# A change to a kernel

A Trainium2 kernel in raw Bass. Each change is traced through the code before it is run; then its result is given, and at the end why.

## The inputs

From the reference program:

~~~python
D_MODEL = 1024
BATCH = 1
SEQ = 512
DEPTH = 1
CHUNK = 64
QBLK = 128
N_MIXERS = 4
N_MEM = 256
ATT_HEADS = 16
ATT_HD = D_MODEL // ATT_HEADS
ML_HEADS = 4
ML_DK = D_MODEL // 2 // ML_HEADS
ML_DV = D_MODEL // ML_HEADS
GLA_HEADS = 4
GLA_DK = D_MODEL // 2 // GLA_HEADS
GLA_DV = D_MODEL // GLA_HEADS
GLA_RANK = 16
GLA_TAU = 16.0
XA_HEADS = 4
XA_HD = D_MODEL // XA_HEADS
D_FF = 2816
CONV_W = 3
DN_ALPHA = (2.0 * DEPTH) ** 0.25
DN_BETA = (8.0 * DEPTH) ** -0.25
LN_EPS = 1e-5
RMS_EPS = 1e-6
FOX_F_BIAS = 2.0
ML_F_BIAS = 3.0
SB_IN = 3 * D_MODEL
FOX_IN = 3 * D_MODEL + ATT_HEADS
ML_WIDTHS = [ML_HEADS * ML_DK, ML_HEADS * ML_DK, ML_HEADS * ML_DV, ML_HEADS * ML_DV, ML_HEADS, ML_HEADS]
GLA_WIDTHS = [GLA_HEADS * GLA_DK, GLA_HEADS * GLA_DK, GLA_HEADS * GLA_DV, GLA_HEADS * GLA_DV, GLA_RANK]
F32 = jnp.float32
DEPTH_2 = 2
N_A = DEPTH_2 // 2
N_B = DEPTH_2 - N_A
EPS = 1e-6
D_FF_2 = ((8 * D_MODEL + 3 * 256 - 1) // (3 * 256)) * 256
SSM_EXPAND = 2
CONV_W_2 = 4
def setup_inputs(seed=0):
    out = dict(first_inputs(seed))
    for name, value in second_inputs(seed + 1).items():
        if name != "x":
            out[name + "_2"] = value
    return out
def setup_inputs(seed=0):
    import zlib
    import numpy as np
    out = dict(_drawn_inputs(seed))
    spreads = {}
    factors = {'ffn_conv_b': 3.667, 'cmp_pos_k_2': 7.18}
    for name, (base, spread) in spreads.items():
        noise = np.random.default_rng([zlib.crc32(name.encode()), seed]).standard_normal(out[name].shape)
        drawn = base * np.exp(spread * noise) if base else spread * noise
        out[name] = __import__('jax').numpy.asarray(drawn.astype(out[name].dtype))
    for name, factor in factors.items():
        out[name] = (out[name] * factor).astype(out[name].dtype)
    return out
~~~

## The kernel

This version passes the check below. Parts that the changes do not touch are left out, as marked.

~~~python
from contextlib import ExitStack, contextmanager
import numpy as np
import concourse.bass as bass
from concourse import mybir
F32 = mybir.dt.float32
F32R = mybir.dt.float32r
BF16 = mybir.dt.bfloat16
ALU = mybir.AluOpType
ACT = mybir.ActivationFunctionType
AX = mybir.AxisListType
P = 128
SEQ, D = 512, 1024
TB = SEQ // P
KC = D // P
# ... lines 15 to 21 left out
HD, ROT = 64, 16
KV, QG = 4, 4
N_CMP, CMP = 31, 32
ALPHA = 2.0 ** 0.25
NEG = -1.0e30
LN_EPS = 1e-5
SOFTPLUS_MAX = 40.0
class Turns:
    def __init__(self):
        self.seen, self.turn, self.step = {}, None, {}
    def __call__(self, sem, n=1):
        self.seen[sem.name] = self.seen.get(sem.name, 0) + n
# ... lines 34 to 40 left out
    def loop(self, eng, count, steps):
        before = dict(self.seen)
        self.step = {s.name: n for s, n in steps.items()}
        with eng.Fori(0, count) as turn:
            self.turn = turn
            yield turn
            self.turn = None
        grown = {k: v - before.get(k, 0) for k, v in self.seen.items() if v != before.get(k, 0)}
        assert grown == {k: v for k, v in self.step.items() if v}, f"a turn waits for {grown}, given {self.step}"
        for k, v in grown.items():
            self.seen[k] = before.get(k, 0) + v * count
        self.step = {}
# ... lines 53 to 69 left out
    for half in range(2):
# ... lines 71 to 78 left out
def rotary_tables():
    half = ROT // 2
# ... lines 81 to 90 left out
def compressed_masks():
    t = np.arange(SEQ).reshape(TB, P).T[:, :, None]
    c = np.arange(CMP)[None, None, :]
    mask = np.where((16 * c + 31 <= t) & (c < N_CMP), 0.0, NEG).astype(np.float32)
    same = (np.arange(P)[:, None] // CMP == np.arange(4)[None, :]).astype(np.float32)
    return np.concatenate([mask.reshape(P, TB * CMP), same], axis=1)
def param_rows(a):
# ... lines 98 to 109 left out
    for tile, entries in enumerate(plan):
        row = 0
        for name, src in entries:
            yield tile, row, name, src
            row += src.shape[0]
# ... lines 115 to 121 stand in the diff
DONE0 = 1
PAIRS0 = 2
TURNED0 = 4
# ... lines 125 to 127 left out
def build(nc, a, out):
    ctx = ExitStack()
    def sem(name):
        return ctx.enter_context(nc.semaphore(name))
    LINE = 512
    top = [33 * LINE]
    def place(name, shape, dt=F32, at=None):
        size = int(np.prod(shape[1:])) * (2 if dt == BF16 else 4)
        offset = top[0] if at is None else at
        if at is None:
            top[0] += -(-size // 32) * 32
        return nc.alloc_sbuf_tensor_at(name, shape, dt, offset=offset)
# ... lines 140 to 143 left out
    acth = place("acth", [P, KC, SEQ], F32R)
    actl = place("actl", [P, KC, SEQ], F32R)
    h = place("h", [P, TB, D])
    ident = place("ident", [P, P])
    ident_b = place("ident_b", [P, P], BF16)
# ... lines 149 to 157 stand in the diff
    causal6 = place("causal6", [P, 6 * P])
    COLS = top[0]
    cols = place("cols", [P, 4 * P])
# ... lines 161 to 166 left out
    c_silu = place("c_silu", [P, KC])
    modv = place("modv", [P, N_MOD])
    gains = place("gains", [P, 5, KC])
# ... lines 170 to 175 stand in the diff
    arena_end = 229368
    assert ARENA + 2 * FC * SEQ * 4 <= arena_end, (ARENA, arena_end)
    hid_h = place("hid_h", [P, FC, SEQ], F32R, at=ARENA)
    hid_l = place("hid_l", [P, FC, SEQ], F32R, at=ARENA + FC * SEQ * 4)
    o = ARENA
# ... lines 181 to 193 stand in the diff
    mraw = place("mraw", [P, 2, KC, 256], at=o); o += 16384
    macc = place("macc", [P, 6, 256], at=o); o += 6144
    macc2 = place("macc2", [P, 2, 256], at=o); o += 2048
# ... lines 197 to 201 left out
    gate_diag = place("gate_diag", [P, KC, P], at=WIDE)
# ... lines 203 to 287 left out
    T_STRIPS = {3: 0, 2: 512, 0: 896, 1: 1024}
# ... lines 289 to 292 left out
    ps = ctx.enter_context(nc.psum_tensor("ps", [P, 8, 512], F32))
# ... lines 294 to 297 left out
    bank_free = sem("bank_free")
    params = sem("params")
# ... lines 300 to 307 left out
    set_up = sem("set_up")
    dve_step = sem("dve_step")
    act_step = sem("act_step")
    h_sum = sem("h_sum")
    norm_moments = sem("norm_moments")
    norm_root = sem("norm_root")
    moments = sem("moments")
# ... lines 315 to 321 stand in the diff
    sp_ready = sem("sp_ready")
    logw_ready = sem("logw_ready")
    w_ready = sem("w_ready")
    o_ready = sem("o_ready")
    o_free = sem("o_free")
# ... lines 327 to 424 left out
    C_SCB, C_SNORM = 216, 240
# ... lines 426 to 428 left out
    def feature_units(w, c0):
        v = w.rearrange("(k p) c -> p k c", p=P)
        return lambda i: v[:, :, bass.ds(c0 + 256 * i, 256)]
# ... lines 432 to 440 stand in the diff
    def _(sp_q):
        turns = Turns()
        parity = [0]
# ... lines 444 to 450 left out
        def feature_loads(pairs, w, c0):
            with turns.loop(sp_q, pairs, {unit_ready: 2}) as i:
                for u in range(2):
                    load(feature_units(w, c0)(2 * i + u))
        def token_loads(halves, w, c0, kc=KC):
            units = -(-kc // 4)
            with turns.loop(sp_q, halves, {unit_ready: units}) as i:
# ... lines 458 to 513 left out
    def _(pe):
        turns = Turns()
# ... lines 516 to 576 left out
        def mod_columns(units):
            for u in range(units):
                pe.wait_ge(mod_acc, MODS + turns(mod_acc))
                for j in range(2):
                    last = nc.tensor.matmul(ps[:, 6, 2 * u + j:2 * u + j + 1], macc[:, u, P * j:P * j + P], ones_c[:],
                                            start=True, stop=True, skip_group_check=True)
            last.then_inc(mod_cols, 1)
        def to_features(src, blocks=TB, chunks=KC, ready=None):
            for t in range(blocks):
                if ready is not None:
# ... lines 587 to 590 left out
                for j in range(chunks // 4):
                    pe.wait_ge(turned_free, turns(turned_free))
                    bank = 4 + (t * (chunks // 4) + j) % 4
                    for c in range(4):
                        last = nc.tensor.transpose(ps[:, bank, P * c:P * c + P],
# ... lines 596 to 640 stand in the diff
            def head_scores(hd):
                for t in range(TB):
                    bank = 2 * (hd % 2) + t // 2
                    if t % 2 == 0 and hd >= 2:
                        pe.wait_ge(probs, 4 * (hd - 1))
                    for c in range(2):
                        last = nc.tensor.matmul(ps[:, bank, MEM * (t % 2):MEM * (t % 2) + MEM],
                                                qx[:, 2 * hd + c, P * t:P * t + P], kx[:, 2 * hd + c, :],
                                                start=t % 2 == 0 and c == 0, stop=c == 1, skip_group_check=True)
# ... lines 650 to 772 left out
        def compressed_weights():
            for side in range(2):
                half = slice(HD * side, HD * side + HD)
                for tb in range(TB):
                    for c in range(KC):
                        c0 = CMP * (KC * (tb % 2) + c)
# ... lines 779 to 790 left out
        def nsa_attention():
            def job_scores(n, g):
                hd, w = query_head(n), n % 2
                for tb in T_STRIPS:
                    if n:
                        pe.wait_ge(n_exps, turns(n_exps))
                    for part, k in enumerate((kdup_l, kdup_h)):
                        nc.tensor.matmul(ps[:, tb, 0:P * tb + P], q_st[:, hd, P * tb:P * tb + P],
                                         k[:, KV * w + g, 0:P * tb + P], start=part == 0, stop=False,
                                         skip_group_check=True)
                    nc.tensor.matmul(ps[:, tb, P * tb:P * tb + P], ident_b[:], causal_b[:], start=False, stop=True,
                                     skip_group_check=True).then_inc(n_scores, 1)
            def job_outputs(n):
                hd, w, pair = query_head(n), n % 2, n // 4
# ... lines 805 to 815 left out
            with turns.loop(pe, KV, {q_in[0]: 64, q_in[1]: 64, v_in: 2, n_exps: 32, n_diag: 8, n_lo: 24,
# ... lines 817 to 819 left out
                for n in range(2 * QG):
# ... lines 821 to 836 left out
                    for r, blocks in enumerate(ROUNDS):
                        if r == 2:
                            pe.wait_ge(n_lo, turns.turn * 24 + turns.seen.get("n_lo", 0) + 1)
                        for b, (sb, tb) in enumerate(blocks):
                            off = T_STRIPS[tb] + P * sb
# ... lines 842 to 855 left out
        def dt_and_sums():
# ... lines 857 to 874 left out
            for t in range(2):
                last = nc.tensor.matmul(ps[:, 5, P:P + SSM_H], ones, dta[:, t, :], start=t == 0, stop=t == 1,
                                        skip_group_check=True)
            last.then_inc(acs_ready, 1)
        def scan():
            segs = [(0, 0, 256), (1, 256, 128), (2, 384, 256), (3, 640, 128)]
            def sum_rows(hd):
                bank = 6 + hd % 2
                for ch in range(2):
                    for b in range(2):
                        last = nc.tensor.matmul(ps[:, bank, 256 * ch + P * b:256 * ch + 256],
                                                dtag[:, 2 * ch + b, hd:hd + 1].to_broadcast([P, P]),
                                                causal6[:, 0:256 - P * b], start=ch == 0 and b == 0, stop=b == 1,
                                                skip_group_check=True)
                last.then_inc(acs_rows, 1)
            pe.wait_ge(acs_out, 1)
            with turns.loop(pe, SSM_G, {group_in: 3, heads_staged: 2, xdt_ready: 1, cb_out: 1, decay_arg: 8, mixed: 8,
# ... lines 892 to 894 left out
                for ch in range(2):
                    for b in range(2):
                        nc.tensor.matmul(ps[:, 6 + ch, 256 * b:256 * b + 256 - P * b],
                                         bst[:, 256 * ch + P * b:256 * ch + P * b + P],
                                         cst[:, 256 * ch + P * b:256 * ch + 256], start=b == 0, stop=True,
                                         skip_group_check=True)
# ... lines 901 to 910 left out
                for hd in range(HPG):
                    pe.wait_ge(mixed, turns(mixed))
                    w = decay[:, hd % 2, :]
                    for t in range(TB):
                        for b in range(t % 2 + 1):
                            key, off, _ = segs[t - t % 2 + b]
                            q0 = off + (P * (t % 2) if b == 0 else 0)
                            last = nc.tensor.matmul(ps[:, t, 64 * hd:64 * hd + 64], w[:, q0:q0 + P],
                                                    xdt[:, key, 64 * hd:64 * hd + 64],
                                                    start=hd == 0 and b == 0, stop=b == t % 2,
                                                    skip_group_check=True)
# ... lines 922 to 935 left out
        feature_pairs(4, acth, actl, mods=QK_MODS)
        token_pairs(2, acth, actl, mods=4)
# ... lines 938 to 944 left out
        token_pairs(2, acth, actl, mods=4, free=h_sum)
# ... lines 946 to 948 left out
        feature_pairs(2, acth, actl, mods=4)
        cross_attention()
        token_pairs(2, acth, actl, mods=4, free=h_sum)
# ... lines 952 to 959 left out
        feature_pairs(4, acth, actl, free=conv_done, after=turn_chunks, extra=tok_steps)
        feature_pairs(1, acth, actl, free=conv_done, after=turn_chunks, extra=tok_steps)
        feature_pairs(1, acth, actl, free=conv_done)
# ... lines 963 to 989 left out
        token_pairs(2, acth, actl, free=branch_out)
# ... lines 991 to 993 left out
    def _(act):
        turns = Turns()
        def split(slot):
            act.wait_ge(raw_full[slot], turns(raw_full[slot], 16))
            nc.scalar.activation(whi[:, slot, :], raw[:, slot, :], ACT.Copy).then_inc(hi_ready, 1)
        PAIR = {marks: 4, raw_full[0]: 16, raw_full[1]: 16}
        def feature_copies(pairs, dst, scale=1.0, n=SEQ):
            with turns.loop(act, pairs, PAIR) as i:
                for u in range(2):
                    for j in range(2):
                        act.wait_ge(marks, turns(marks))
                        nc.scalar.activation(dst[:, 4 * i + 2 * u + j, 0:n], ps[:, 2 * u + j, 0:n], ACT.Copy,
                                             scale=scale).then_inc(bank_free, 1)
# ... lines 1007 to 1021 left out
        def modulated_block(hi, t, gain, shift, chunks=KC):
            for j in range(chunks // 4):
# ... lines 1024 to 1029 left out
                else:
                    act.wait_ge(turned_free, TURNED0 + turns(turned_free) - 2)
                    for c in range(4):
                        cc = 4 * j + c
                        last = nc.scalar.activation(temporary[:, P * c:P * c + P],
                                                    ps[:, 4 + r % 4, P * c:P * c + P], ACT.Identity,
                                                    scale=gain(cc), bias=shift(cc) if shift else 0.0)
                    last.then_inc(act_step, 1)
                    act.wait_ge(act_step, turns(act_step))
                nc.scalar.activation(hi[:, 4 * j:4 * j + 4, P * t:P * t + P],
                                     temporary.rearrange("p (c q) -> p c q", c=4), ACT.Copy).then_inc(turned_hi, 1)
# ... lines 1041 to 1043 left out
        def norm_rows(t):
            act.wait_ge(norm_root, turns(norm_root))
            nc.scalar.activation(normed[:, t, :], h[:, t, :], ACT.Copy, scale=norm_rstd[:, t:t + 1]) \
# ... lines 1047 to 1050 left out
                if t:
                    modulated_block(hi, t - 1, gain, shift)
            modulated_block(hi, TB - 1, gain, shift)
        def load_gb(n):
# ... lines 1055 to 1079 stand in the diff
                for t in range(TB):
                    nc.scalar.activation(px[:, hd % 2, t, :],
                                         ps[:, 2 * (hd % 2) + t // 2, MEM * (t % 2):MEM * (t % 2) + MEM], ACT.Exp,
                                         bias=small[:, 4 * (hd % 2) + t:4 * (hd % 2) + t + 1],
# ... lines 1084 to 1086 left out
            for hd in range(XA_HEADS):
                if hd + 1 < XA_HEADS:
                    exps(hd + 1)
                for m in range(MB):
                    act.wait_ge(probs_turned, 2 * hd + m + 1)
                    nc.scalar.activation(pxt[:, m, :], ps[:, 4 + m, :], ACT.Copy).then_inc(probs_copied, 1)
                for c in range(2):
                    act.wait_ge(heads_out, 2 * hd + c + 1)
                    nc.scalar.activation(acth[:, 2 * hd + c, :], ps[:, 6 + c, :], ACT.Copy).then_inc(evac_hi, 1)
        def conv_ffn():
            with turns.loop(act, FC // 2, PAIR | {hid_ready: 2, conv_done: 4, hid_value: 2}) as i:
# ... lines 1098 to 1111 left out
                for j in range(2):
                    act.wait_ge(hid_value, HID0 + turns(hid_value))
                    nc.scalar.activation(hid_h[:, 2 * i + j, :], conv_t[:, j, :], ACT.Copy).then_inc(evac_hi, 1)
                act.wait_ge(hid_ready, turns(hid_ready, 2))
        def branch_copies(kc, last=False, branch=branch, following=None):
# ... lines 1117 to 1135 left out
        def gated_ffn(layer, last=False, following=None):
# ... lines 1137 to 1149 left out
        def conv_pairs(pairs, first, to_tokens):
            with turns.loop(act, pairs, PAIR | {conv_done: 4, tok_turned: 4 * to_tokens}) as i:
                for u in range(2):
                    for j in range(2):
# ... lines 1154 to 1156 left out
                        nc.scalar.activation(conv4[:, b, :], ps[:, b, :], ACT.Identity,
                                             scale=cols[:, bass.ds(C_SCW + 72 + c, 1)],
                                             bias=cols[:, bass.ds(C_SCB + c, 1)]).then_inc(taps, 1)
# ... lines 1160 to 1172 left out
        def mamba():
# ... lines 1174 to 1200 left out
            act.wait_ge(act_step, turns(act_step))
            nc.scalar.activation(dt_e[:], dt_e[:], ACT.Ln, bias=1.0).then_inc(dt_log, 1)
            act.wait_ge(acs_out, 1)
            nc.scalar.activation(eacs[:], acs[:], ACT.Exp)
            nc.scalar.activation(tail[:], tail[:], ACT.Exp).then_inc(tail_ready, 1)
        def scan():
            act.wait_ge(tok_free, 4 + 20)
            with turns.loop(act, SSM_G, {decay_arg: 8, group_y: 1}) as g:
                act.wait_ge(group_y, turns(group_y) - 1 + DONE0)
                for dst, src in ((bst[:], bct[:, g, :]), (cst[:], bct[:, 4 + g, :]),
                                 (btk[:], tok[:, 0:2, bass.ds(P * g + DI, P)])):
                    nc.scalar.activation(dst, src, ACT.Copy).then_inc(group_in, 1)
                for hd in range(HPG):
                    act.wait_ge(decay_arg, turns(decay_arg))
                    nc.scalar.activation(decay[:, hd % 2, :], decay[:, hd % 2, :], ACT.Exp).then_inc(decay_exp, 1)
        def rotated_out(dst, banks):
            for b in range(banks):
                act.wait_ge(rot_ready, turns(rot_ready))
                n = turns.seen["rot_ready"] - 1
                nc.scalar.activation(dst[:, b, :], ps[:, 4 + n % 4, :], ACT.Copy).then_inc(rot_hi, 1)
        def compression():
            for w in range(2):
                act.wait_ge(dup_free, KV * w + KV)
                nc.scalar.activation(kcph[:, w, :, :], kcp[:, w, :, :], ACT.Copy).then_inc(blocks_hi, 1)
            rotated_out(kdup_h, 2 * KV)
            act.wait_ge(hid_padded, 2)
            for w in range(2):
                act.wait_ge(marks, turns(marks))
                split(0)
                for j in range(2):
# ... lines 1231 to 1234 left out
                    nc.scalar.activation(hid_v[:, j, :, :, 0:N_CMP] if w else hid_k[:, j, :, 0:N_CMP], x, ACT.Silu) \
                        .then_inc(bank_free, 1)
                split(1)
        def nsa_attention():
            def job_exps(n):
                for tb, off in T_STRIPS.items():
                    act.wait_ge(n_max, turns(n_max))
                    w = P * tb + P
                    nc.scalar.activation(pn[:, n % 2, off:off + w], ps[:, tb, 0:w], ACT.Exp,
                                         bias=nst[:, n % 2, 0, tb:tb + 1],
                                         accum_out=nst[:, n % 2, 1, tb:tb + 1]).then_inc(n_exps, 1)
            with turns.loop(act, KV, {n_max: 32, n_turned: 24, n_outs: 2}) as g:
                job_exps(0)
                for n in range(2 * QG):
                    if n + 1 < 2 * QG:
                        job_exps(n + 1)
                    for r, blocks in enumerate(ROUNDS):
                        act.wait_ge(n_turned, turns(n_turned))
                        w = P * len(blocks)
                        nc.scalar.activation(pnt_h[:, 512 * r:512 * r + w], ps[:, 4 + (3 * n + r) % 2, 0:w],
                                             ACT.Copy).then_inc(n_hi, 1)
                    if n in (QG, 2 * QG - 1):
                        act.wait_ge(n_outs, turns(n_outs))
                        pair = int(n > QG)
# ... lines 1259 to 1265 stand in the diff
            n = src.shape[0]
            act.dma_start(x_in[row:row + n, tile, :], src).then_inc(params, 16)
        turned_his(acth)
# ... lines 1269 to 1271 left out
        nc.scalar.activation(cols[:], ps[:, 4, :], ACT.Copy).then_inc(turned_hi, 1)
# ... lines 1273 to 1275 left out
        feature_copies(2, q_t, 0.125)
        feature_copies(2, k_t)
        token_splits(2)
        stick_breaking()
        act.wait_ge(o_free, 2 + KC)
# ... lines 1281 to 1313 left out
        for t in range(TB):
            act.wait_ge(marks, turns(marks))
            nc.scalar.activation(v_h[:, t, :], ps[:, t, :], ACT.Copy).then_inc(v_hi, 1)
# ... lines 1317 to 1321 left out
        nc.scalar.activation(w_gate_h[:], w_gate[:], ACT.Copy).then_inc(gate_hi, 1)
# ... lines 1323 to 1339 left out
        branch_copies(KC, branch=branch_low, following=(acth, *modulation(3, 72)))
        gated_ffn(1, last=True)
    @block.vector
    def _(dve):
        turns = Turns()
# ... lines 1345 to 1348 left out
        def lo_part(dst, src, hi):
            return nc.vector.tensor_tensor(dst, src, hi.bitcast(F32), ALU.subtract)
# ... lines 1351 to 1410 left out
        def norm_block(t):
            dve.wait_ge(h_ready, turns.seen["h_ready"])
# ... lines 1413 to 1415 left out
        def residual_norm(kc=KC, mods=0, col=0, then_norm=False):
            units = -(-kc // 4)
            def finish(t):
# ... lines 1419 to 1422 left out
                nc.vector.tensor_tensor(x, x, gb[:, 1, :], ALU.add).then_inc(h_ready, 1)
# ... lines 1424 to 1426 left out
            for i in range(2):
# ... lines 1428 to 1435 left out
                for t in range(TB):
                    dve.wait_ge(marks, turns(marks))
                    x = h[:, t, 512 * i:512 * i + 512]
                    nc.vector.scalar_tensor_tensor(out=x, in0=x, scalar=ALPHA, in1=ps[:, t, :], op0=ALU.mult,
                                                   op1=ALU.add).then_inc(h_sum, 1)
# ... lines 1441 to 1449 left out
                if i == 0:
                    split(1)
                    if mods:
# ... lines 1453 to 1480 stand in the diff
                for k in range(2):
                    dve.wait_ge(scores, 2 * hd + k + 1)
                    last = nc.vector.tensor_reduce(small[:, 16 + b + 2 * k:18 + b + 2 * k],
                                                   ps[:, 2 * (hd % 2) + k, :].rearrange("p (t m) -> p t m", t=2),
                                                   AX.X, ALU.max)
                last.then_inc(dve_step, 1)
                dve.wait_ge(dve_step, turns(dve_step))
                nc.vector.tensor_scalar(small[:, b:b + 4], small[:, 16 + b:20 + b], -1.0, None, ALU.mult) \
                    .then_inc(score_max, 1)
            def normalise(hd):
# ... lines 1491 to 1494 left out
                nc.vector.tensor_tensor(px[:, hd % 2, :, :], px[:, hd % 2, :, :],
                                        small[:, 24 + b:28 + b].unsqueeze(2).to_broadcast([P, TB, MEM]),
                                        ALU.mult).then_inc(probs_normed, 1)
            maxima(0)
            for hd in range(XA_HEADS):
# ... lines 1500 to 1502 left out
                for c in range(2):
                    dve.wait_ge(evac_hi, turns(evac_hi))
                    lo_part(actl[:, 2 * hd + c, :], ps[:, 6 + c, :], acth[:, 2 * hd + c, :]).then_inc(heads_free, 1)
        def conv_ffn():
            with turns.loop(dve, FC // 2, {hi_ready: 2, taps: 4, dve_step: 4, gated: 2, evac_hi: 2,
# ... lines 1508 to 1529 left out
                for j in range(2):
                    dve.wait_ge(evac_hi, turns(evac_hi))
                    lo_part(hid_l[:, 2 * i + j, :], conv_t[:, j, :], hid_h[:, 2 * i + j, :]).then_inc(hid_ready, 1)
# ... lines 1533 to 1590 left out
        def gated_ffn(gate, last=False):
# ... lines 1592 to 1644 left out
        def scan():
            dve.wait_ge(tail_ready, 1)
            with turns.loop(dve, SSM_G, {heads_staged: 2, dve_step: 4, cb_ready: 1, acs_rows: 8, head_y: 8,
# ... lines 1648 to 1663 left out
                for hd in range(HPG):
# ... lines 1665 to 1667 left out
                    for t in range(TB):
                        ch, b = t // 2, t % 2
                        off, n = 384 * ch + 256 * b, 256 - P * b
# ... lines 1671 to 1704 left out
        def rotate(src, chunks, outputs, hi, lo, table):
            def split_out(c):
                for n in range(outputs * c, outputs * c + outputs):
                    dve.wait_ge(rot_hi, turns(rot_hi))
                    bank = 4 + (turns.seen["rot_hi"] - 1) % 4
# ... lines 1710 to 1748 left out
        def compressed_weights():
# ... lines 1750 to 1754 left out
            mask = cmp_mask[:, 0:TB * CMP].rearrange("p (t c) -> p t c", t=TB).unsqueeze(2)
# ... lines 1756 to 1772 left out
            nc.vector.tensor_tensor(pc[:], pc[:], wide(3), ALU.mult).then_inc(c_probs, 1)
        def nsa_attention():
# ... lines 1775 to 1778 left out
            with turns.loop(dve, KV, {dve_step: 8, n_scores: 32, n_hi: 24, n_exps: 32, n_out_hi: 2}) as g:
                for tb in T_STRIPS:
                    maximum(0, tb)
                for n in range(2 * QG):
# ... lines 1783 to 1799 left out
                    if n in (QG, 2 * QG - 1):
                        pair = int(n > QG)
                        dve.wait_ge(n_out_hi, turns(n_out_hi))
                        lo_part(actl[:, 2 * g + pair, :], ps[:, 6 + pair, :], acth[:, 2 * g + pair, :]) \
                            .then_inc(n_taken, 1)
        def make_diag(gate):
            last = nc.vector.tensor_tensor(gate_diag[:], ident[:].unsqueeze(1).to_broadcast([P, KC, P]),
                                           modv[:, gate:gate + KC].unsqueeze(2).to_broadcast([P, KC, P]), ALU.mult)
            return last.then_inc(diag_ready, 1)
        dve.sem_inc(bank_free, FREE0)
# ... lines 1810 to 1814 left out
        dve.sem_inc(group_y, DONE0)
        dve.sem_inc(n_taken, PAIRS0)
        dve.sem_inc(mod_acc, MODS)
# ... lines 1818 to 1827 stand in the diff
        dve.wait_ge(turned_hi, turns(turned_hi))
        nc.vector.tensor_copy(small[:, 0:1], cols[:, 0:1]).then_inc(turned_free, 1)
        dve.wait_ge(c_ready, 1)
        splits(4, mods=QK_MODS, col=0)
        token_banks(2, lambda i, t: nc.vector.tensor_copy(v_s[:, t, bass.ds(512 * i, 512)], ps[:, t, :]),
# ... lines 1833 to 1836 left out
        token_banks(2, lambda i, t: nc.vector.tensor_copy(vx[:, t, bass.ds(512 * i, 512)], ps[:, t, :]), nt=MB,
                    mods=2, col=56)
        residual_norm(mods=4, col=64)
        turned_los(actl, acth)
# ... lines 1841 to 1844 left out
        turned_los(actl, acth)
# ... lines 1846 to 1853 left out
        modulated_los(actl, acth, shape=(0, 0))
# ... lines 1855 to 1859 left out
        lo_part(wdt_l[:], wdt[:], wdt_h[:]).then_inc(wdt_lo, 1)
# ... lines 1861 to 1870 left out
        modulated_los(actl, acth, shape=(2, 24))
# ... lines 1872 to 1875 left out
        modulated_los(actl, acth, shape=(4, 96))
# ... lines 1877 to 1879 left out
        for t in range(TB):
            dve.wait_ge(v_hi, t + 1)
            lo_part(v_l[:, t, :], ps[:, t, :], v_h[:, t, :]).then_inc(bank_free, 1)
# ... lines 1883 to 1887 left out
        modulated_los(actl, acth, shape=(1, 48))
# ... lines 1889 to 1896 left out
        modulated_los(actl, acth, shape=(3, 72))
        split(1)
        turns(marks, 10)
        gated_ffn(88, last=True)
    @block.gpsimd
    def _(pool):
        turns = Turns()
        def inverse_roots(eps, src=mean_var[:, :, 1], dst=rstd[:], n=TB):
            pool.wait_ge(moments, turns(moments))
            nc.gpsimd.tensor_scalar(dst, src, eps, None, ALU.add).then_inc(pool_step, 1)
# ... lines 1907 to 1909 left out
        def block_root(t, eps, ready, mv, dst, done):
            pool.wait_ge(ready, turns(ready))
            nc.gpsimd.tensor_scalar(dst[:, t:t + 1], mv[:, t, 1:2], eps, None, ALU.add).then_inc(pool_step, 1)
# ... lines 1913 to 1929 left out
        def scan():
            pool.wait_ge(acs_out, 1)
            pool.wait_ge(tok_free, 4 + 20)
            with turns.loop(pool, SSM_G, {group_y: 1, heads_staged: 2, decay_exp: 8, cb_out: 1, mixed: 8,
# ... lines 1934 to 1940 left out
                for hd in range(HPG):
# ... lines 1942 to 1945 left out
                    if hd < TB:
                        nc.gpsimd.tensor_tensor(
                            dx[:, hd, :].rearrange("p (h d) -> p h d", h=HPG),
                            tok[:, hd, bass.ds(512 * g, 512)].rearrange("p (h d) -> p h d", h=HPG),
                            heads[:, 2, bass.ds(HPG * g, HPG)].unsqueeze(2).to_broadcast([P, HPG, 64]), ALU.mult) \
# ... lines 1951 to 1956 left out
        nc.gpsimd.memset(strict_b[:], 0.0).then_inc(pool_step, 1)
        pool.wait_ge(pool_step, turns(pool_step))
        nc.gpsimd.affine_select(out=strict_b[:], in_=strict_b[:], pattern=[[1, P]], compare_op=ALU.is_gt, fill=NEG,
                                base=0, channel_multiplier=-1).then_inc(set_up, 1)
        nc.gpsimd.memset(causal_b[:], 0.0).then_inc(pool_step, 1)
        pool.wait_ge(pool_step, turns(pool_step))
        nc.gpsimd.affine_select(out=causal_b[:], in_=causal_b[:], pattern=[[-1, P]], compare_op=ALU.is_ge, fill=NEG,
# ... lines 1964 to 1980 stand in the diff
        mod_loads(2, 4, a["mod_w_2"][1], 8)
        block_roots(LN_EPS, False)
        mod_loads(2, 4, a["mod_w_2"][1], 16)
# ... lines 1984 to 2002 left out
        with turns.loop(pool, KV, {n_taken: 2, v_in: 2, n_diag: 8, n_fac: 8}) as g:
            for n in range(2 * QG):
                if n == 0:
# ... lines 2006 to 2008 left out
                    nc.gpsimd.tensor_copy(v_st[:, :, :, :, 1, :].rearrange("p s t w c -> p (s t) w c"),
                                          v_hl[:].rearrange("p s t (w c) -> p (s t) w c", w=2)
                                          [:, :, :, bass.ds(HD * g, HD)]).then_inc(v_in, 1)
# ... lines 2012 to 2034 left out
    for name, array in given.items():
# ... lines 2036 to 2042 left out
~~~

## The check

Each version is built for the chip and then run in the instruction-level simulator with its race detector on. The run must end, and the outputs must be finite and agree with the reference within bounds. A version can fail by a data race, a semaphore race, a deadlock, NaN or inf, wrong values, a read of memory that it has not written, or a refusal by the build. The simulator fills memory that was never written with NaN and refuses most reads of bytes that still belong to an earlier tile.

## Change 1, to the kernel above

~~~diff
--- before.py
+++ after.py
@@ -115,7 +115,7 @@
 N_PARAMS = 2 + 15
 N_MOD = 2 * 48 + 16
 NSA_PARAMS = 6
-SET_UP = 5
+SET_UP = 6
 FREE0 = 4
 SLOTS = 2
 HID0 = 2
@@ -149,9 +149,9 @@
     strict_b = place("strict_b", [P, P], BF16)
     causal_b = place("causal_b", [P, P], BF16)
     SUFFIX = top[0]
-    neg_suffix = place("neg_suffix", [P, P])
+    neg_suffix = place("neg_suffix", [P, P], F32R)
     ONES = top[0]
-    neg_ones = place("neg_ones", [P, P])
+    neg_ones = place("neg_ones", [P, P], F32R)
     norm_stats = place("norm_stats", [P, TB, 2, 6], at=ONES)
     norm_mv = place("norm_mv", [P, TB, 2], at=ONES + 192)
     norm_rstd = place("norm_rstd", [P, TB], at=ONES + 224)
@@ -170,6 +170,7 @@
     top[0] = -(-top[0] // LINE) * LINE
     WIDE = top[0]
     gb = place("gb", [P, 2, D])
+    suffix_in = place("suffix_in", [P, P], at=WIDE)
     conv_t = place("conv_t", [P, 4, SEQ], at=WIDE)
     top[0] = -(-top[0] // LINE) * LINE
     ARENA = top[0]
@@ -181,13 +182,13 @@
     q_t = place("q_t", [P, KC, SEQ], at=o); o += 16384
     k_t = place("k_t", [P, KC, SEQ], at=o); o += 16384
     v_s = place("v_s", [P, TB, D], at=o); o += 16384
-    qst = place("qst", [P, 2, SEQ], at=o); o += 4096
-    kst = place("kst", [P, 2, SEQ], at=o); o += 4096
-    vst = place("vst", [P, 2, TB, P], at=o); o += 4096
+    PAIR_COLS = 2560
+    sp = place("sp", [P, 2, PAIR_COLS], at=o); o += 2 * PAIR_COLS * 4
+    sp_h = place("sp_h", [P, PAIR_COLS], F32R, at=o); o += PAIR_COLS * 4
+    sp_l = place("sp_l", [P, PAIR_COLS], F32R, at=o); o += PAIR_COLS * 4
     CAUSAL = 1280
-    sp_e = place("sp_e", [P, 2, CAUSAL], at=o); o += 2 * CAUSAL * 4
-    sp = place("sp", [P, 2, CAUSAL], at=o); o += 2 * CAUSAL * 4
-    wts = place("wts", [P, 2, CAUSAL], at=o); o += 2 * CAUSAL * 4
+    wts = [place("wts0", [P, CAUSAL], at=WIDE), place("wts1", [P, CAUSAL], at=o)]
+    o += CAUSAL * 4
     assert o <= arena_end, (o, arena_end)
     x_in = place("x_in", [P, 4, P], at=ARENA)
     o = ARENA + 69632
@@ -315,7 +316,8 @@
     rstd_ready = sem("rstd_ready")
     h_ready = sem("h_ready")
     evac_hi = sem("evac_hi")
-    staged = sem("staged")
+    sp_hi = sem("sp_hi")
+    sp_lo = sem("sp_lo")
     z_ready = sem("z_ready")
     capped = sem("capped")
     log_ready = sem("log_ready")
@@ -432,9 +434,16 @@
     def token_units(w, c0, k0, nk):
         v = w.rearrange("(k p) c -> p k c", p=P)
         return lambda i: v[:, k0:k0 + nk, bass.ds(c0 + 512 * i, 512)]
-    def strip(sb):
-        bank, c0 = [(0, 0), (1, 0), (2, 0), (1, 384)][sb]
-        return bank, c0, [0, 512, 896, 1152][sb], SEQ - P * sb
+    UNITS = (((0, 0),), ((1, 0),), ((0, 1), (0, 3)), ((1, 1), (1, 3)), ((0, 2), (1, 2)))
+    def unit_of(hd, sb):
+        return {0: hd, 1: 2 + hd, 3: 2 + hd, 2: 4}[sb]
+    def unit_cols(hd, sb):
+        return {0: 0, 1: 0, 3: 384, 2: 256 * hd}[sb]
+    def pair_cols(hd, sb):
+        return 512 * unit_of(hd, sb) + unit_cols(hd, sb)
+    W_OFF = {0: 0, 1: 512, 3: 896, 2: 1024}
+    def keys_of(sb):
+        return SEQ - P * sb
     engines = ExitStack()
     block = engines.enter_context(nc.Block())
     @block.sync
@@ -596,45 +605,94 @@
                                                    src[:, t, P * (4 * j + c):P * (4 * j + c) + P], ident[:])
                     last.then_inc(turned, 1)
         def stick_breaking():
+            def score(bank, pair, hd, sb, start):
+                half, c0 = slice(HD * hd, HD * hd + HD), unit_cols(hd, sb)
+                nc.tensor.matmul(ps[:, bank, c0:c0 + keys_of(sb)], k_t[half, pair, P * sb:P * sb + P],
+                                 q_t[half, pair, P * sb:SEQ], start=start, stop=False, skip_group_check=True)
+            def mask(bank, hd, sb):
+                c0 = unit_cols(hd, sb)
+                return nc.tensor.matmul(ps[:, bank, c0:c0 + P], ident_b[:], strict_b[:], start=False, stop=False,
+                                        skip_group_check=True)
+            def first_scores(pair):
+                if pair:
+                    pe.wait_ge(sp_ready, 2 * pair)
+                score(0, pair, 0, 0, True)
+                score(1, pair, 1, 0, True)
+                mask(0, 0, 0)
+                mask(1, 1, 0).then_inc(z_ready, 1)
+                score(2, pair, 0, 1, True)
+                score(4, pair, 1, 2, True)
+                score(4, pair, 0, 2, False)
+                score(3, pair, 1, 1, True)
+                score(2, pair, 0, 3, False)
+                score(3, pair, 1, 3, False)
+                for sb in (1, 2, 3):
+                    for hd in range(2):
+                        last = mask(unit_of(hd, sb), hd, sb)
+                last.then_inc(z_ready, 1)
+            def bank_of(pair, u):
+                return 5 + (5 * pair + u) % 2
+            def sums(pair, u):
+                bank = bank_of(pair, u)
+                for part in (sp_h, sp_l):
+                    for hd, sb in UNITS[u]:
+                        c0, n = unit_cols(hd, sb), keys_of(sb)
+                        for j in range(sb, TB):
+                            nj, off = keys_of(j), pair_cols(hd, j)
+                            last = nc.tensor.matmul(ps[:, bank, c0 + n - nj:c0 + n],
+                                                    (neg_suffix if j == sb else neg_ones)[:], part[:, off:off + nj],
+                                                    start=False, stop=part is sp_l and j == TB - 1,
+                                                    skip_group_check=True)
+                last.then_inc(logw_ready, 1)
+            def head_units(pair):
+                if pair:
+                    pe.wait_ge(w_ready, 5 * pair)
+                for u in range(2):
+                    score(bank_of(pair, u), pair, u, 0, True)
+                for u in range(2):
+                    mask(bank_of(pair, u), u, 0)
+                pe.wait_ge(sp_hi, pair + 1)
+                pe.wait_ge(sp_lo, pair + 1)
+                sums(pair, 0)
+                sums(pair, 1)
+            def tail_units(pair):
+                pe.wait_ge(w_ready, 5 * pair + 2)
+                for sb in (1, 3):
+                    for hd in range(2):
+                        score(bank_of(pair, 2 + hd), pair, hd, sb, sb == 1)
+                for sb in (1, 3):
+                    for hd in range(2):
+                        mask(bank_of(pair, 2 + hd), hd, sb)
+                sums(pair, 2)
+                sums(pair, 3)
+                pe.wait_ge(w_ready, 5 * pair + 3)
+                for hd in range(2):
+                    score(bank_of(pair, 4), pair, hd, 2, hd == 0)
+                    mask(bank_of(pair, 4), hd, 2)
+                sums(pair, 4)
+            def values(pair):
+                pe.wait_ge(o_free, 2 + pair)
+                pe.wait_ge(w_ready, 5 * pair + 5)
+                for sb in range(TB):
+                    for hd in range(2):
+                        half, c0 = slice(HD * hd, HD * hd + HD), P * pair + HD * hd
+                        last = nc.tensor.matmul(ps[half, 7, P * sb:SEQ], v_s[:, sb, c0:c0 + HD],
+                                                wts[hd][:, W_OFF[sb]:W_OFF[sb] + keys_of(sb)], start=sb == 0,
+                                                stop=sb == TB - 1, skip_group_check=True)
+                last.then_inc(o_ready, 1)
             banks_out()
             turns_out()
-            with turns.loop(pe, 4, {staged: 6, w_ready: 12, sp_ready: 4, o_free: 2}):
-                for pair in range(2):
-                    pe.wait_ge(staged, turns(staged, 3))
-                    for hd in range(2):
-                        half = slice(64 * hd, 64 * hd + 64)
-                        for sb in (0, 1, 3, 2):
-                            bank, c0, _, n = strip(sb)
-                            nc.tensor.matmul(ps[:, 3 * hd + bank, c0:c0 + n], kst[half, pair, P * sb:P * sb + P],
-                                             qst[half, pair, P * sb:SEQ], start=sb != 3, stop=False,
-                                             skip_group_check=True)
-                            last = nc.tensor.matmul(ps[:, 3 * hd + bank, c0:c0 + P], ident_b[:], strict_b[:],
-                                                    start=False, stop=False, skip_group_check=True)
-                            if sb != 1:
-                                last.then_inc(z_ready, 1)
-                    for hd in range(2):
-                        pe.wait_ge(sp_ready, turns(sp_ready))
-                        for sb in (2, 3, 1, 0):
-                            bank, c0, _, n = strip(sb)
-                            for j in range(sb, TB):
-                                _, _, offj, nj = strip(j)
-                                last = nc.tensor.matmul(ps[:, 3 * hd + bank, c0 + n - nj:c0 + n],
-                                                        (neg_suffix if j == sb else neg_ones)[:],
-                                                        sp[:, hd, offj:offj + nj],
-                                                        start=False, stop=j == TB - 1, skip_group_check=True)
-                            if sb != 3:
-                                last.then_inc(logw_ready, 1)
-                    pe.wait_ge(o_free, turns(o_free))
-                    for hd in range(2):
-                        half = slice(64 * hd, 64 * hd + 64)
-                        pe.wait_ge(w_ready, turns(w_ready, 3))
-                        for sb in range(TB):
-                            _, _, off, n = strip(sb)
-                            last = nc.tensor.matmul(ps[half, 6 + pair, P * sb:SEQ], vst[:, pair, sb, half],
-                                                    wts[:, hd, off:off + n], start=sb == 0, stop=sb == TB - 1,
-                                                    skip_group_check=True)
-                    last.then_inc(o_ready, 1)
-            pe.wait_ge(o_free, turns.seen["o_free"] + 2)
+            first_scores(0)
+            for pair in range(KC + 1):
+                if pair + 1 < KC:
+                    first_scores(pair + 1)
+                if pair:
+                    tail_units(pair - 1)
+                    values(pair - 1)
+                if pair < KC:
+                    head_units(pair)
+            pe.wait_ge(o_free, 2 + KC)
+            turns(o_free, KC)
         def cross_attention():
             banks_out()
             turns_out()
@@ -1055,25 +1113,44 @@
             act.dma_start(gb[:, 0, :], a["ln_g"][0:1, n, :].to_broadcast([P, D])).then_inc(gb_in, 16)
             act.dma_start(gb[:, 1, :], a["ln_b"][0:1, n, :].to_broadcast([P, D])).then_inc(gb_in, 16)
         def stick_breaking():
-            with turns.loop(act, 4, {capped: 4, act_step: 4, logw_ready: 12, o_ready: 2}) as i:
-                for pair in range(2):
+            PARTS = (slice(0, 1024), slice(1024, PAIR_COLS))
+            def exponentials(pair):
+                for n, c in enumerate(PARTS):
+                    act.wait_ge(capped, 2 * pair + n + 1)
+                    nc.scalar.activation(sp[:, pair % 2, c], sp[:, pair % 2, c], ACT.Exp).then_inc(act_step, 1)
+            def logarithms(pair):
+                act.wait_ge(act_step, turns(act_step, 2))
+                for c in PARTS:
+                    nc.scalar.activation(sp[:, pair % 2, c], sp[:, pair % 2, c], ACT.Ln, bias=1.0) \
+                        .then_inc(log_ready, 1)
+            def weights(pair, u):
+                act.wait_ge(o_ready, pair)
+                act.wait_ge(logw_ready, 5 * pair + u + 1)
+                bank = 5 + (5 * pair + u) % 2
+                if u < 4:
+                    off = W_OFF[UNITS[u][0][1]]
+                    last = nc.scalar.activation(wts[u % 2][:, off:off + 512], ps[:, bank, :], ACT.Exp)
+                else:
                     for hd in range(2):
-                        act.wait_ge(capped, turns(capped))
-                        nc.scalar.activation(sp_e[:, hd, :], sp_e[:, hd, :], ACT.Exp) \
-                            .then_inc(act_step, 1)
-                        act.wait_ge(act_step, turns(act_step))
-                        nc.scalar.activation(sp_e[:, hd, :], sp_e[:, hd, :], ACT.Ln, bias=1.0) \
-                            .then_inc(log_ready, 1)
-                    for hd in range(2):
-                        for strips in ((2,), (3, 1), (0,)):
-                            act.wait_ge(logw_ready, turns(logw_ready))
-                            for sb in strips:
-                                bank, c0, off, n = strip(sb)
-                                last = nc.scalar.activation(wts[:, hd, off:off + n],
-                                                            ps[:, 3 * hd + bank, c0:c0 + n], ACT.Exp)
-                            last.then_inc(w_ready, 1)
-                    act.wait_ge(o_ready, turns(o_ready))
-                    nc.scalar.activation(acth[:, 2 * i + pair, :], ps[:, 6 + pair, :], ACT.Copy).then_inc(evac_hi, 1)
+                        last = nc.scalar.activation(wts[hd][:, W_OFF[2]:W_OFF[2] + 256],
+                                                    ps[:, bank, 256 * hd:256 * hd + 256], ACT.Exp)
+                last.then_inc(w_ready, 1)
+            exponentials(0)
+            logarithms(0)
+            for pair in range(KC + 1):
+                if pair + 1 < KC:
+                    exponentials(pair + 1)
+                if pair:
+                    for u in (2, 3, 4):
+                        weights(pair - 1, u)
+                if pair + 1 < KC:
+                    logarithms(pair + 1)
+                if pair:
+                    act.wait_ge(o_ready, pair)
+                    nc.scalar.activation(acth[:, pair - 1, :], ps[:, 7, :], ACT.Copy).then_inc(evac_hi, 1)
+                if pair < KC:
+                    for u in range(2):
+                        weights(pair, u)
         def cross_attention():
             def exps(hd):
                 act.wait_ge(score_max, hd + 1)
@@ -1259,7 +1336,7 @@
                         nc.scalar.activation(acth[:, 2 * g + pair, :], ps[:, 6 + pair, :], ACT.Copy) \
                             .then_inc(n_out_hi, 1)
         act.dma_start(ident[:], a["c_ident"]).then_inc(ident_in, 16)
-        act.dma_start(neg_suffix[:], a["c_neg_suffix"]).then_inc(params, 16)
+        act.dma_start(suffix_in[:], a["c_neg_suffix"]).then_inc(params, 16)
         act.dma_start(causal6[:], a["c_causal6"]).then_inc(params, 16)
         act.wait_ge(pool_step, 1)
         for tile, row, name, src in param_rows(a):
@@ -1453,28 +1530,33 @@
                         mod_store(mods, col)
             finish(TB - 1)
         def stick_breaking():
-            with turns.loop(dve, 4, {z_ready: 12, log_ready: 4, evac_hi: 2}) as i:
-                for pair in range(2):
-                    for hd in range(2):
-                        for strips in ((0,), (1, 3), (2,)):
-                            dve.wait_ge(z_ready, turns(z_ready))
-                            for sb in strips:
-                                bank, c0, off, n = strip(sb)
-                                last = nc.vector.tensor_scalar(sp_e[:, hd, off:off + n],
-                                                               ps[:, 3 * hd + bank, c0:c0 + n], SOFTPLUS_MAX, None,
-                                                               ALU.min)
-                        last.then_inc(capped, 1)
-                    for hd in range(2):
-                        dve.wait_ge(log_ready, turns(log_ready))
-                        for sb in range(TB):
-                            bank, c0, off, n = strip(sb)
-                            last = nc.vector.scalar_tensor_tensor(
-                                out=sp[:, hd, off:off + n], in0=ps[:, 3 * hd + bank, c0:c0 + n], scalar=1.0,
-                                in1=sp_e[:, hd, off:off + n], op0=ALU.mult, op1=ALU.max)
-                        last.then_inc(sp_ready, 1)
+            PARTS = (slice(0, 2), slice(2, 5))
+            def banked(x, c):
+                return x[:, 512 * c.start:512 * c.stop].rearrange("p (b n) -> p b n", n=512)
+            def caps(pair):
+                for n, c in enumerate(PARTS):
+                    dve.wait_ge(z_ready, 2 * pair + n + 1)
+                    nc.vector.tensor_scalar(banked(sp[:, pair % 2], c), ps[:, c, :], SOFTPLUS_MAX, None, ALU.min) \
+                        .then_inc(capped, 1)
+            def maxima(pair):
+                for n, c in enumerate(PARTS):
+                    dve.wait_ge(log_ready, 2 * pair + n + 1)
+                    x = banked(sp[:, pair % 2], c)
+                    nc.vector.scalar_tensor_tensor(out=x, in0=ps[:, c, :], scalar=1.0, in1=x, op0=ALU.mult,
+                                                   op1=ALU.max).then_inc(sp_ready, 1)
+            caps(0)
+            maxima(0)
+            for pair in range(KC + 1):
+                if pair + 1 < KC:
+                    caps(pair + 1)
+                if pair < KC:
+                    dve.wait_ge(sp_hi, pair + 1)
+                    lo_part(sp_l[:], sp[:, pair % 2, :], sp_h[:]).then_inc(sp_lo, 1)
+                if pair + 1 < KC:
+                    maxima(pair + 1)
+                if pair:
                     dve.wait_ge(evac_hi, turns(evac_hi))
-                    lo_part(actl[:, 2 * i + pair, :], ps[:, 6 + pair, :], acth[:, 2 * i + pair, :]) \
-                        .then_inc(o_free, 1)
+                    lo_part(actl[:, pair - 1, :], ps[:, 7, :], acth[:, pair - 1, :]).then_inc(o_free, 1)
         def cross_attention():
             def maxima(hd):
                 b = 4 * (hd % 2)
@@ -1818,10 +1900,12 @@
         dve.sem_inc(turned_free, 4)
         dve.sem_inc(o_free, 2)
         dve.sem_inc(unit_ready, SLOTS)
-        nc.vector.memset(neg_ones[:], -1.0).then_inc(set_up, 1)
         nc.vector.memset(ones_c[:], 1.0).then_inc(set_up, 1)
         dve.wait_ge(ident_in, 16)
         nc.vector.tensor_copy(ident_b[:], ident[:]).then_inc(set_up, 1)
+        nc.vector.tensor_scalar(neg_ones[:], ident[:], 0.0, -1.0, ALU.mult, ALU.add).then_inc(set_up, 1)
+        dve.wait_ge(params, 16 * N_PARAMS)
+        nc.vector.tensor_copy(neg_suffix[:], suffix_in[:]).then_inc(set_up, 1)
         turned_los(actl, acth)
         split(0)
         split(1)
@@ -1964,17 +2048,11 @@
                                 base=0, channel_multiplier=1).then_inc(set_up, 1)
         mod_loads(4, QK_MODS, a["mod_w_2"][0], 0)
         mod_loads(2, 4, a["mod_w_2"][0], 16)
-        pool.wait_ge(bank_free, 4 + 24)
-        with turns.loop(pool, 4, {o_free: 2, staged: 6}) as i:
-            for pair in range(2):
-                pool.wait_ge(o_free, turns(o_free))
-                c = 2 * i + pair
-                nc.gpsimd.tensor_copy(qst[:, pair, :], q_t[:, c, :]).then_inc(staged, 1)
-                pool.wait_ge(staged, turns(staged))
-                nc.gpsimd.tensor_copy(kst[:, pair, :], k_t[:, c, :]).then_inc(staged, 1)
-                pool.wait_ge(staged, turns(staged))
-                nc.gpsimd.tensor_copy(vst[:, pair, :, :], v_s[:, :, bass.ds(P * c, P)]).then_inc(staged, 1)
-                pool.wait_ge(staged, turns(staged))
+        for pair in range(KC):
+            pool.wait_ge(sp_ready, 2 * pair + 2)
+            if pair:
+                pool.wait_ge(logw_ready, 5 * pair)
+            nc.gpsimd.tensor_copy(sp_h[:], sp[:, pair % 2, :]).then_inc(sp_hi, 1)
         pool.wait_ge(o_free, 2 + KC)
         mod_loads(2, 2, a["mod_w_2"][1], 0)
         mod_loads(2, 2, a["mod_w_2"][1], 4)
~~~

### Trace

1. Hunks in diff order.
 - SET_UP 5→6.
 - neg_suffix and neg_ones become F32R.
 - suffix_in is a new 512-byte view at WIDE, over gb.
 - qst, kst, vst and sp_e go. sp becomes [P,2,2560], sp_h and sp_l [P,2560] F32R, wts0 sits at WIDE and wts1 in the arena.
 - Semaphore staged goes; sp_hi and sp_lo come.
 - strip becomes UNITS, unit_cols, pair_cols and W_OFF.
 - The PE, ACT and DVE stick_breaking bodies are unrolled over 8 pairs: score banks 0-4, weight banks 5/6, output bank 7.
 - The suffix DMA goes to suffix_in. DVE set-up makes neg_ones and neg_suffix. Pool stages sp_h instead of q/k/v.

2. Set-up count. DVE increments set_up for ones_c, ident_b, neg_ones and neg_suffix; Pool for strict_b and causal_b. That is 6 = SET_UP. neg_ones is ident*0-1, read after `dve.wait_ge(ident_in, 16)`. neg_suffix is copied after `dve.wait_ge(params, 16 * N_PARAMS)`, so all 17 DMAs have landed. Those DMAs wait in ACT only for `pool_step, 1`, which does not need DVE. No cycle arises.

3. Arena. q_t, k_t and v_s take 49152 bytes; sp 20480, to 69632; sp_h to 79872; sp_l to 90112; wts1 to 95232. The old end was 92160, and the mod buffers at 69632 + 16384 + 6144 + 2048 already reach 94208. The total needs ARENA, whose parts are left out. The growth over the printed end of macc2 is 1024 bytes. The assert would decide; the printed lines give no violation.
 mraw starts exactly where sp ends, so sp is clear of it. sp_h is written by Pool after its own mod_loads; sp_l after sp_hi; wts1 after logw_ready. PE's macc reads come earlier on PE's in-order queue. Pool's next mod_loads follow `pool.wait_ge(o_free, 2 + KC)`, after every reader.

4. WIDE. Can gb's DMA meet wts0 or suffix_in? The calls of load_gb are in left-out lines. The printed `act.wait_ge(o_free, 2 + KC)` stands right after stick_breaking, and a load after it is safe. An earlier load would be a clash, but none is printed.

5. Does PE read q_t and k_t before ACT has written them? Pool's wait for bank_free 28 is gone. PE now runs `banks_out()` first, whose body is left out; each q_t/k_t evacuation increments bank_free, and the name and place fit a wait for all of them. v_s is first read in values(0), after w_ready 5, which chains back to DVE's maxima, behind DVE's v_s copies.

6. Columns. Bank 0 holds hd0 sb0 and bank 1 hd1 sb0, 512 each. Banks 2 and 3 hold sb1 at 0-383 and sb3 at 384-511. Bank 4 holds hd0 sb2 at 0-255 and hd1 at 256-511. caps and maxima read whole banks, and all columns are written. In bank 4 the start falls on hd1, and hd0 then has clear bits and overwrites, as the Trainium skill's PSUM page states for disjoint columns. Banks 2 and 3 work likewise. Masks follow scores and add.

7. Order across engines, pair 0.
 - PE: first_scores(0), z_ready 2. DVE: caps(0). ACT: Exp, then `turns(act_step, 2)`, then Ln. DVE: maxima(0), sp_ready 2.
 - PE: first_scores(1) waits for sp_ready 2. DVE: caps(1) on slot 1. Pool: sp_h, sp_hi 1. DVE: sp_l, sp_lo 1. ACT does Exp(1) and Ln(1), then weights(0,0).
 - PE: head_units(0) writes banks 5 and 6 after the sp_ready 2 wait, so after DVE's older read of mod columns in bank 6. sums give logw_ready 1 and 2; ACT gives w_ready 2.
 - PE, pair=1: first_scores(2) waits for sp_ready 4, given by maxima(1), which waits for Ln(1) and stands behind the sp_hi 1 wait on DVE's queue. tail_units(0) waits for w_ready 2, then 3; values(0) for 5. ACT reaches weights(0,2) after exponentials(2), which needs caps(2), which needs first_scores(2), already issued ahead. No cycle.
 - Pool's sp_h(1) waits for logw_ready 5, the end of sums(0,4). DVE's sp_l(1) follows sp_hi 2, so neither part is overwritten early.

8. Middle and last trips. At pair=4, caps(5) overwrites slot 1, last read by Pool's sp_h(3); DVE waited for sp_hi 4 one trip before. At pair=8, PE runs tail_units(7) and values(7) only, ACT weights(7,2..4) and the copy, DVE the last lo_part. o_free ends at 2+8=10, matching `2 + KC`. values(7) needs o_free 9, given by pair 6's lo_part.

9. Weight banks. For pair 1, units 0..4 use banks 6,5,6,5,6. Units 2 and 3 wait for w_ready 7, unit 4 for 8, and the next head for 10. Each wait covers ACT's read of that bank. wts rows: u=2 writes 512..1023, which is sb1 at 512 and sb3 at 896; u=4 writes 1024..1279. values waits for 5*pair+5, and ACT's rewrites wait for `o_ready, pair`. Both agree.

10. Operands. sums pairs F32R with F32R. Pool touches only SBUF. DVE's scalar_tensor_tensor has one PSUM input and an exact in-place SBUF one. Masked scores give exp 0, ln 1 = 0, and max with -1e30 gives 0, which is finite.

11. Row tiles. `score(4, pair, 1, 2, True)` and `score(4, pair, 0, 2, False)` are neighbours, on rows 64-127 and 0-63, writing one bank in all quadrants. The PSUM page warns that different row tiles may not write one bank at once, and nothing stands between these two. In tail unit 4 a full-row mask separates them; here it does not. This is a real hazard on silicon. Against it, the TensorE page has matmuls start and finish in program order, their columns are disjoint, and both accesses are on one engine's queue. Whether the simulator reports such a pair is not shown. It remains the main doubt.

12. Weighing. Counts, slots and banks agree on all trips, and no wait lacks its increment. The riskiest new access is the bank 4 pair, closed only by PE's queue order; next is wts0 over gb, closed by the o_free 10 wait if the load follows it. The forecast is a pass, with a PSUM bank conflict as the likeliest failure.

Verdict before the run: it passes the check (chance of passing: 70 in 100).

### Result

The version failed with a data race.

~~~text
PsumBankConflict: PSUM bank conflict (core 0): PE WRITE(ps) and the earlier PE WRITE(ps) both use PSUM bank 4, partitions 0-31, and nothing orders them: the earlier instruction is PE instruction #666 and engine PE is only synchronized with PE instructions through #660. PSUM collision: two Tensor Engine matmuls from different row tiles (stationary operands at SBUF partitions 64 and 0, tiling mode 64x128) write the same PSUM bank quadrant (partitions 0-127 and 0-127) without ordering. The PE array runs different row tiles of one tiling mode concurrently; on trn2 this is NRT error 1004 (PSUM_COLLISION) at 4 or more fp32 columns per matmul and silently wrong sums at 1-2 columns.
Prior Instruction I-1234 :  PE Matmult out=[dt.float32@ps_set+2304:[[4096, 128], [1, 256]]] in=[dt.float32@q_t_80_set+262400:[[4096, 64], [1, 256]], dt.float32@k_t_81_set+262400:[[4096, 64], [1, 128]]] start_tensor_calc=True stop_tensor_calc=False tile_size=(64, 128) tile_position=(64, 0) 
Current Instruction I-1235 :  PE Matmult out=[dt.float32@ps_set+2048:[[4096, 128], [1, 256]]] in=[dt.float32@q_t_80_set+256:[[4096, 64], [1, 256]], dt.float32@k_t_81_set+256:[[4096, 64], [1, 128]]] start_tensor_calc=False stop_tensor_calc=False tile_size=(64, 128) tile_position=(0, 0) 
~~~

## Trying a fix

Step 11 found this fault. I-1234 is `score(4, pair, 1, 2, True)` at row position 64, I-1235 `score(4, pair, 0, 2, False)` at 0, both in bank 4. A completion wait must separate them. Tail unit 4 mixes the same row tiles, so it gets one too.

~~~diff
--- before.py
+++ after.py
@@ -319,4 +319,5 @@
     sp_hi = sem("sp_hi")
     sp_lo = sem("sp_lo")
+    row_turn = sem("row_turn")
     z_ready = sem("z_ready")
     capped = sem("capped")
@@ -608,6 +609,7 @@
             def score(bank, pair, hd, sb, start):
                 half, c0 = slice(HD * hd, HD * hd + HD), unit_cols(hd, sb)
-                nc.tensor.matmul(ps[:, bank, c0:c0 + keys_of(sb)], k_t[half, pair, P * sb:P * sb + P],
-                                 q_t[half, pair, P * sb:SEQ], start=start, stop=False, skip_group_check=True)
+                return nc.tensor.matmul(ps[:, bank, c0:c0 + keys_of(sb)], k_t[half, pair, P * sb:P * sb + P],
+                                        q_t[half, pair, P * sb:SEQ], start=start, stop=False,
+                                        skip_group_check=True)
             def mask(bank, hd, sb):
                 c0 = unit_cols(hd, sb)
@@ -622,5 +624,6 @@
                 mask(1, 1, 0).then_inc(z_ready, 1)
                 score(2, pair, 0, 1, True)
-                score(4, pair, 1, 2, True)
+                score(4, pair, 1, 2, True).then_inc(row_turn, 1)
+                pe.wait_ge(row_turn, turns(row_turn))
                 score(4, pair, 0, 2, False)
                 score(3, pair, 1, 1, True)
@@ -668,5 +671,9 @@
                 pe.wait_ge(w_ready, 5 * pair + 3)
                 for hd in range(2):
-                    score(bank_of(pair, 4), pair, hd, 2, hd == 0)
+                    if hd:
+                        pe.wait_ge(row_turn, turns(row_turn))
+                    last = score(bank_of(pair, 4), pair, hd, 2, hd == 0)
+                    if hd == 0:
+                        last.then_inc(row_turn, 1)
                     mask(bank_of(pair, 4), hd, 2)
                 sums(pair, 4)
~~~

Each first score in a shared bank now increments `row_turn` on completion, and PE waits for it before the other row tile's score. Eight pairs give two increments and two waits each, so the count ends at 16 and no wait precedes its increment. The other printed banks keep one row tile between semaphore waits. The patch adds one semaphore and no memory. What remains is a fault that the early stop hid, such as an overlap in WIDE or the arena. Chance of passing: 80 in 100.

The patched version passed the check.

The run confirms that the completion wait in `first_scores` clears the reported pair. The patched version was not run on a chip. The patch cures the fault: in bank 4 head 0's score now starts only after head 1's has completed. It gives up the overlap of those two matmuls. The wait in tail unit 4 was not tested alone, so its need is not proven. No further printed place needs mending.

## Why change 1 failed

The deciding rule is in the Trainium skill's PSUM page and in the message: different row tiles of one tiling mode may not write one bank × quadrant at once, even at disjoint columns, and software must order them. A chip would be harmed too: the page measures error 1004 from 4 fp32 columns per matmul, and these have 256. The kernel before the change kept the heads apart with `ps[:, 3 * hd + bank, ...]`.

The trace in hindsight. Step 11 quoted the right pair and the right warning, then set them aside because "matmuls start and finish in program order", columns are disjoint and the queue is one engine's. None of these orders the writes. The TensorE page shows row tiles running concurrently, starts about 4 ns apart, so ordered starts and ends still overlap. The `half` slices and the shared bank 4 showed the fault before the run. Step 6 closed bank 4 on `has_written` bits alone, which settles accumulation but not collision. Step 12 repeated the error when it took the bank 4 pair as "closed only by PE's queue order". Step 8 has a harmless slip: slot 1 is last read by DVE's own `lo_part` into `sp_l` for pair 3, not by Pool's copy, and `caps(5)` waits through `z_ready` for `first_scores(5)`, which waits through `sp_ready` for `maxima(4)`, issued after that `lo_part` on the same engine.

Step 11 also cleared tail unit 4 because "a full-row mask separates them". No run tests that claim: the failing version stopped earlier, and the patched version adds a wait there besides the mask. The doubt in steps 4 and 12 about `gb` met no failure in the patched version, whose edits leave it alone.

To carry over. When matmuls from different row tiles of one tiling mode write the same PSUM bank and 32-partition quadrant, look for something that makes the second wait until the first has completed. PE queue order and disjoint columns do not replace it.
